# A change to a kernel

A Trainium2 kernel in Tile. Each change is traced through the code before it is run; then its result is given, and at the end why.

## The inputs

From the reference program:

~~~python
D_MODEL = 1024
BATCH = 1
SEQ = 512
DEPTH = 2
GRID_W = 64
CTX_LEN = 256
HEAD_DIM = 64
ROPE_BASE = 10000.0
EPS = 1e-6
NEG_INF = -1e30
ATTN_SCALE = HEAD_DIM ** -0.5
Q_BLOCK = 128
CHUNK = 128
A_GROUPS = 4
A_GROUP_DIM = 128
A_WIDTH = A_GROUPS * A_GROUP_DIM
B_HEADS = 4
B_QK_WIDTH = 2 * B_HEADS * HEAD_DIM
B_V_DIM = 2 * HEAD_DIM
B_V_WIDTH = B_HEADS * B_V_DIM
KV_START = 2 * A_WIDTH + B_QK_WIDTH
EVEN_IN = 2 * A_WIDTH + 2 * B_QK_WIDTH + B_V_WIDTH
EVEN_OUT = A_WIDTH + B_V_WIDTH
C_HEADS = 16
C_KV_HEADS = 4
C_GROUP = C_HEADS // C_KV_HEADS
WINDOW = 128
C_Q_WIDTH = C_HEADS * HEAD_DIM
C_KV_WIDTH = C_KV_HEADS * HEAD_DIM
C_IN = C_Q_WIDTH + 2 * C_KV_WIDTH
FFN_HIDDEN = ((8 * D_MODEL + 3 * 256 - 1) // (3 * 256)) * 256
N_EVEN = (DEPTH + 1) // 2
N_ODD = DEPTH // 2
N_MIXERS = 2
EXPAND = 2
D_INNER = EXPAND * D_MODEL
HG_HEAD_DIM = 128
HG_HEADS = D_INNER // HG_HEAD_DIM
HG_CHUNK = 32
N_HG_LAYERS = (DEPTH + 1) // 2
MLA_NOPE_DIM = 128
MLA_ROPE_DIM = 64
def setup_inputs(seed=0):
    out = dict(first_inputs(seed))
    for name, value in second_inputs(seed + 1).items():
        if name != "x":
            out[name + "_2"] = value
    return out
def setup_inputs(seed=0):
    import zlib
    import numpy as np
    out = dict(_drawn_inputs(seed))
    spreads = {}
    factors = {'norm1_g': 8.0,
     'norm2_g': 6.494,
     'sgu_b': 3.498,
     'diff_lq1': 200.0,
     'diff_lk1': 4.092,
     'diff_lq2': 4.177,
     'diff_subln_g': 8.0,
     'odd_sink': 8.0,
     'final_g': 2.7,
     'mla_qa_norm_2': 3.384,
     'ada_b_2': 3.043}
    for name, (base, spread) in spreads.items():
        noise = np.random.default_rng([zlib.crc32(name.encode()), seed]).standard_normal(out[name].shape)
        drawn = base * np.exp(spread * noise) if base else spread * noise
        out[name] = __import__('jax').numpy.asarray(drawn.astype(out[name].dtype))
    for name, factor in factors.items():
        out[name] = (out[name] * factor).astype(out[name].dtype)
    return out
~~~

## The kernel

This version passes the check below. Parts that the changes do not touch are left out, as marked.

~~~python
import math
from collections import deque
from contextlib import ExitStack
import numpy as np
import concourse.bass as bass
import concourse.tile as tile
from concourse import mybir
from concourse._compat import with_exitstack
F32 = mybir.dt.float32
F32R = mybir.dt.float32r
I32 = mybir.dt.int32
AF = mybir.ActivationFunctionType
# ... lines 13 to 15 left out
TL, TC = 512, 256
T = TL + TC
KD = D // 128
# ... lines 19 to 43 left out
class Norm:
    def __init__(self, groups):
        self.groups = groups
        self.acts = None
        self.hi = [0] * len(groups)
        self.lo = [0] * len(groups)
        self.stats = 0
class Kern:
    def __init__(self, tc, A, ctx):
        self.tc, self.A, self.nc = tc, A, tc.nc
        self.n = 0
        self.t = 0.0
        self.cp = ctx.enter_context(tc.tile_pool(name="cp", bufs=1))
        self.wp = ctx.enter_context(tc.tile_pool(name="wp", bufs=3))
        self.hp = ctx.enter_context(tc.tile_pool(name="hp", bufs=8))
        self.np = ctx.enter_context(tc.tile_pool(name="np", bufs=1))
        self.pp = ctx.enter_context(tc.tile_pool(name="pp", bufs=1, space=bass.MemoryType.PSUM))
        self.dp = ctx.enter_context(tc.tile_pool(name="dp", bufs=1, space=bass.MemoryType.DRAM))
        self.sb = None
        self.rp = tc.tile_pool(name="rp", bufs=1, side="right")
        self.rpool = self.rp.__enter__()
        self.cap = {"pj": 4, "sc": 4}
        self.live = {}
        self.banks = deque(range(8))
        self.own, self.cur = {}, None
        self.wq, self.wraw, self.wsp = deque(), deque(), deque()
        self.sides = []
        self.adone = [0, 0, 0, 0]
        self.hold = False
    def phase(self, name, **bufs):
        self.bufs = bufs
        return self.tc.tile_pool(name=name, bufs=1, reuse_waits="tile")
# ... lines 76 to 78 left out
    def tg(self, tag, shape, dt=F32, name=None):
        return self.sb.tile(shape, dt, tag=tag, bufs=self.bufs[tag], name=self.nm(name or tag))
    def t3(self, shape, dt=F32, name="t"):
        return self.tg("t3", shape, dt, name)
    def t2(self, shape, dt=F32, name="t2"):
        return self.tg("t2", shape, dt, name)
    def t6(self, shape, dt=F32, name="t6"):
        return self.tg("t6", shape, dt, name)
    def th(self, shape, dt=F32, name="h"):
        return self.hp.tile(shape, dt, tag="h", bufs=8, name=self.nm(name))
    def ac(self, shape=None, dt=F32, name="ac"):
        return self.np.tile(shape or [128, 2 * T], dt, tag="ac", bufs=8, name=self.nm(name))
    def ps(self, shape, tag="pj", key=None):
        b = self.banks.popleft()
        self.own.setdefault((key or self.cur, tag), deque()).append(b)
        return self.pp.tile(shape, F32, tag=f"b{b}", bufs=1, name=self.nm(tag))
# ... lines 95 to 100 left out
    def const(self, shape, name, dt=F32):
        return self.cp.tile(shape, dt, tag=name, name=name)
    def run(self, streams, filler=None, limit=3):
        pending, active = deque(streams), []
        fill = [filler, 0.0, None] if filler is not None else None
        while pending or active:
            self.background()
            while pending and len(active) < limit:
                active.append([pending.popleft(), self.t, None])
            for s in active:
                if s[2] is not None and s[2]():
                    s[2] = None
            pick = next((s for s in active if s[2] is None and s[1] <= self.t), None)
            if pick is None and fill is not None:
                if fill[2] is not None and fill[2]():
                    fill[2] = None
                if fill[2] is None and fill[1] <= self.t:
                    pick = fill
            if pick is None:
                cand = [s[1] for s in active + ([fill] if fill else []) + self.sides if s[2] is None]
                assert cand, "all streams wait"
                self.t = max(self.t, min(cand))
                self.background(True)
                continue
            w = self.step(pick)
            if w is StopIteration:
                if pick is fill:
                    fill = None
                else:
                    active.remove(pick)
            elif callable(w):
                pick[2] = w
            else:
                pick[1] = self.t + (w or 0.0)
        if fill is not None:
            self.run([fill[0]])
    def step(self, s):
        cur, self.cur = self.cur, id(s[0])
# ... lines 139 to 144 left out
    def side(self, gen):
        self.sides.append([gen, 0.0, None, 0.0])
# ... lines 147 to 161 left out
    def drain(self, gen):
# ... lines 163 to 167 left out
    def give(self, tag, n, key=None):
# ... lines 169 to 173 left out
    def until(cond):
        while not cond():
            yield cond
# ... lines 177 to 219 left out
    def split(self, x, shape, hi=None, lo=None, name="x"):
        if hi is None:
            hi = self.t3(shape, F32R, name + "h")
        if lo is None:
            lo = self.t3(shape, F32R, name + "l")
        self.nc.scalar.copy(hi, x)
        self.nc.vector.tensor_tensor(out=lo, in0=x, in1=hi.bitcast(F32), op=ALU.subtract)
        return hi, lo
    def want(self, *srcs):
        self.wq.extend(srcs)
    def _ahead(self, nraw, nsp):
# ... lines 231 to 236 left out
        while self.wraw and len(self.wsp) < nsp:
            src, v = self.wraw.popleft()
            a, b = src.shape[1:]
            hi = self.wp.tile([128, 1024], F32R, tag="wh", bufs=3, name=self.nm("wh"))[:, :a * b].rearrange("p (a b) -> p a b", b=b)
            lo = self.wp.tile([128, 1024], F32R, tag="wl", bufs=3, name=self.nm("wl"))[:, :a * b].rearrange("p (a b) -> p a b", b=b)
# ... lines 242 to 244 left out
    def weight(self, src):
        if not self.wsp:
            self._ahead(3, 1)
        got, hi, lo = self.wsp.popleft()
# ... lines 249 to 255 left out
    def proj(self, srcs, acts, evac, cols=BOTH):
# ... lines 257 to 260 left out
        for src in srcs:
            hi, lo = self.weight(src)
# ... lines 263 to 304 left out
    def proj_tok(self, srcs, acts, evac):
# ... lines 306 to 308 left out
        for t in range(6):
# ... lines 310 to 312 left out
            for k in range(8):
                ah, al = acts[k]
                hi, lo = ws[k // 4]
# ... lines 316 to 366 left out
    def norm(self, h, groups, l, gname, sc, sh, avail=None, gate=None, alloc=None, pre=None):
        nc = self.nc
        nm = Norm(groups)
        box = {}
        def consts():
            if "g" not in box:
                box["g"] = self.gain(gname, self.mod[l][:, 8 * sc:8 * sc + 8, :])
                box["sh"] = self.mod[l][:, 8 * sh:8 * sh + 8, :]
                if pre is not None:
                    gp = box["gp"] = self.const([128, 8, 1], self.nm("gp"))
                    nc.vector.tensor_tensor(out=gp, in0=box["g"][:, :, 0:1], in1=pre.unsqueeze(2), op=ALU.mult)
            return box["g"], box["sh"]
        def group(gi):
# ... lines 380 to 383 left out
            yield from self.until(lambda: nm.stats == gi)
            accs = [[], []] if two else [[]]
            for k in range(KD):
                if avail is not None:
                    yield from self.until(lambda: avail(gi, k))
# ... lines 389 to 399 left out
            if two:
                rs.append(self.rtile(n // 128))
# ... lines 402 to 408 left out
            if gate is not None:
                yield from self.until(gate)
            yield from self.until(lambda: self.adone[l] >= 8 * max(sc, sh) + 8)
# ... lines 412 to 416 left out
            gv = box["gp"][:, :, 0] if two else g[:, :, v]
            tp = [self.ps([128, n], "sc") for _ in range(2)]
            def low(k):
                hi, lo = (self.av(a, c0, c1) for a in nm.acts[k])
                nc.vector.scalar_tensor_tensor(out=lo, in0=tp[k % 2], scalar=shv[:, k, v:v + 1], in1=hi.bitcast(F32), op0=ALU.add, op1=ALU.subtract)
                nm.lo[gi] = k + 1
            for k in range(KD):
# ... lines 424 to 428 left out
                nm.hi[gi] = k + 1
# ... lines 430 to 444 left out
        for gi in range(len(groups)):
            self.side(group(gi))
# ... lines 447 to 454 left out
    def ada(self, first):
# ... lines 456 to 460 left out
        def load():
# ... lines 462 to 469 left out
            raws.append(raw)
# ... lines 471 to 473 left out
        for u in range(first, last):
# ... lines 475 to 478 left out
            yield from self.until(lambda: not self.hold)
# ... lines 480 to 495 left out
            nc.vector.tensor_reduce(out=o, in_=pt.rearrange("p m (j v) -> p m v j", v=32)[:, :, 0:2, :], axis=AX.X, op=ALU.add)
            bo, _ = SMALL[f"ada_b{l}"]
            b = self.small[:, bo + m:bo + m + 2].unsqueeze(2).to_broadcast([128, 2, 2])
            nc.vector.tensor_tensor(out=o, in0=o, in1=b, op=ALU.add)
# ... lines 500 to 503 left out
    def need(self, l, n):
        def wait():
            yield lambda: self.adone[l] >= n
        self.run([wait()])
    def gain(self, name, sc):
        g = self.const([128, 8, 2], self.nm("gain"))
        gb = self.sm(name).unsqueeze(2).to_broadcast([128, 8, 2])
# ... lines 511 to 525 stand in the diff
                v = 0 if c1 <= TL else 1
                self.nc.vector.scalar_tensor_tensor(out=h[k][:, c0:c1], in0=p, scalar=gate[:, k, v:v + 1], in1=h[k][:, c0:c1], op0=ALU.mult, op1=ALU.add)
        return evac
    def out_proj(self, w, acts, evac, groups, count):
        for gi, g in enumerate(groups):
            for k in range(KD):
                yield from self.proj(w(k), acts, evac(k, g), (g,))
                count[gi] = k + 1
# ... lines 534 to 542 left out
    def out_lead(self, w, acts, evac, groups, count):
# ... lines 544 to 546 left out
        for u in range(2):
            for m in range(4):
                hi, lo = self.weight(w[m][u])
                for kk in range(8):
                    k = 8 * u + kk
                    yield from self.until(lambda: acts[k] is not None)
                    ah, al = acts[k]
                    for i, (wt, a) in enumerate(((hi, ah), (hi, al), (lo, ah))):
# ... lines 555 to 560 left out
                if u:
                    evac(m, g)(ps[m])
                    count[0] = m + 1
                    self.give("pj", 1)
        for k in range(4, KD):
            yield from self.proj(w[k], acts, evac(k, g), (g,))
            count[0] = k + 1
        for gi, g in list(enumerate(groups))[1:]:
            for k in range(KD):
                yield from self.proj(w[k], acts, evac(k, g), (g,))
                count[gi] = k + 1
    BLOCKS = ((0, 5), (5, 10), (10, 16), (16, 22))
    def ffn_order(self, l):
        A = self.A
        win = [[A["ffn_in"][l, j, i] for i in range(2)] for j in range(KH)]
        wout = [[A["ffn_out"][l, m][:, j0:j1] for m in range(KD)] for j0, j1 in self.BLOCKS]
        seen = 0
        order = []
        for b, (j0, j1) in enumerate(self.BLOCKS):
# ... lines 580 to 583 left out
            order.extend(wout[b])
        return win, wout, order + wout[-1]
    def ffn(self, ws, nm, h, gate, cols, groups, count):
        nc = self.nc
        win, wout, _ = ws
# ... lines 589 to 591 left out
        def ev_g(j):
            def ev(*ps):
                s = sil[j] = self.tg("sil", [128, n])
# ... lines 595 to 597 left out
        def ev_u(j):
            def ev(*ps):
# ... lines 600 to 602 left out
                t = self.tg("hid", [128, 2, n], F32R)
                hid[j] = self.split(s, None, t[:, 0], t[:, 1])
            return ev
        seen = 0
        for b, (j0, j1) in enumerate(self.BLOCKS):
# ... lines 608 to 616 left out
            if b < len(self.BLOCKS) - 1:
                for k in range(KD):
                    yield from self.proj([wout[b][k]], acts, self.residual(h, gate, k, cols), cols)
            else:
                yield from self.out_proj(lambda k: [wout[b][k]], acts, lambda k, g: self.residual(h, gate, k, (g,)), groups, count)
    def softmax_exp(self, parts, scale):
# ... lines 623 to 632 left out
        yield sum(p.shape[1] for p, _ in parts) * 1.04 + 300
# ... lines 634 to 636 left out
        yield sum(p.shape[1] for p, _ in parts) * 0.85 + 600
        if n > 1:
            tot = self.tiny(1, "tot")
            nc.vector.tensor_tensor(out=tot, in0=sums[:, 0:1], in1=sums[:, 1:2], op=ALU.add)
# ... lines 641 to 651 left out
    def even_mixer(self, ws, nm, evac, groups, count):
        nc = self.nc
        tok, fm, wout, _ = ws
        self.sguw = self.table("sguw", [128, 4, 128])
        lam = self.const([128, 1], "lam")
        pr = self.wide(64, "pr")
        e = self.tiny(2, "le")
        for i, (q, k) in enumerate((("lq1", "lk1"), ("lq2", "lk2"))):
            nc.vector.tensor_tensor(out=pr, in0=self.sm(q), in1=self.sm(k), op=ALU.mult)
            nc.vector.tensor_reduce(out=e[:, i:i + 1], in_=pr, axis=AX.X, op=ALU.add)
# ... lines 662 to 670 left out
        def ev_u(pl, pc):
            t = self.tg("u", [128, T])
            nc.scalar.activation(t[:, :TL], pl, AF.Gelu)
            nc.scalar.activation(t[:, TL:], pc, AF.Gelu)
            u.append(t)
# ... lines 676 to 691 left out
            self.drain(self.proj([fm[m]], acts, ev_u))
        e2 = self.tiny(2, "le2")
        nc.scalar.activation(e2, e, AF.Exp)
# ... lines 695 to 711 stand in the diff
            pmL, pmC = self.ps([128, 4, 128]), self.ps([128, 2, 128])
            for n in range(6):
                pm = pmL[:, n] if n < 4 else pmC[:, n - 4]
# ... lines 715 to 717 left out
            for pm, n0, w in ((pmL, 0, 4), (pmC, 4, 2)):
                t = self.tg("rt", [128, 4, 128], name="cm")[:, :w]
                nc.vector.tensor_tensor(out=t, in0=pm, in1=bs.to_broadcast([128, w, 128]), op=ALU.add)
# ... lines 721 to 729 left out
        def ev_vv(t, pt):
            if t == 0:
                vv.append(self.t6([128, 6, 256], name="vv"))
            nc.scalar.copy(vv[-1][:, t], pt)
# ... lines 734 to 739 stand in the diff
            for gi, g in enumerate(groups):
                yield from self.until(lambda: all(a is not None for a in y[gi]))
                for k in range(KD):
                    yield from self.proj([wout[k]], y[gi], evac(k, g), ((0, g[1] - g[0]),))
                    count[gi] = k + 1
        return gen
    def pipeline(self, work, out):
        self.hold = True
        self.run([self.until(lambda: not any(self.live.values()))])
        cap = self.cap
        self.cap = {"pj": 1, "sc": 0}
        work.banks = [self.banks.popleft() for _ in range(7)]
        fill = [out(work.y), 0.0, None]
        def advance(n):
            for _ in range(n):
                self.background()
                if fill[2] is not None:
                    if not fill[2]():
                        return
                    fill[2] = None
                w = self.step(fill)
                if callable(w):
                    fill[2] = w
        work.order(advance)
        self.banks.extend(work.banks)
        self.cap = cap
        self.hold = False
        self.run([fill[0]])
# ... lines 768 to 771 left out
        out = [A["odd_out"][m] for m in range(KD)]
        return tok, fm, out, fm[8:] + tok + fm[:8] + out + out
    def odd_mixer(self, ws, nm, evac, groups, count):
        nc = self.nc
# ... lines 776 to 795 stand in the diff
        self.drain(self.first(fm[8:], nm, [ev_k, ev_k]))
        acts = nm.acts
        self.drain(self.proj_tok(tok, acts, ev_v))
# ... lines 799 to 805 stand in the diff
        tok = [[A["hg_tok"][p, i] for i in range(2)] for p in range(8)]
        out = [[A["hg_out"][m][:, 0:8], A["hg_out"][m][:, 8:16]] for m in range(KD)]
        order = []
        for h in range(16):
# ... lines 810 to 812 left out
            order.append(fm[h][3])
        return tok, fm, out, order + self.lead_order(out, 2)
    def hgrn(self, ws, nm, out):
# ... lines 816 to 828 left out
        nc.vector.tensor_scalar(out=om, in0=lb, scalar1=-1.0, scalar2=1.0, op0=ALU.mult, op1=ALU.add)
# ... lines 830 to 834 left out
        def ev_s(h, name):
            def ev(pl, pc):
                s = hd[h][name] = self.t3([128, T], name="h" + name)
                nc.scalar.activation(s[:, :TL], pl, AF.Sigmoid)
                nc.scalar.activation(s[:, TL:], pc, AF.Sigmoid)
                nc.vector.tensor_tensor(out=s[:, :TL], in0=s[:, :TL], in1=pl, op=ALU.mult)
                nc.vector.tensor_tensor(out=s[:, TL:], in0=s[:, TL:], in1=pc, op=ALU.mult)
            return ev
        def ev_f(h, d):
            def ev(pl, pc):
# ... lines 845 to 850 left out
                for sl, p in ((slice(0, TL), pl), (slice(TL, T), pc)):
                    nc.scalar.activation(f[:, sl], p, AF.Sigmoid)
                    nc.scalar.activation(kr[:, sl], p, AF.Sigmoid, scale=-1.0)
                nc.vector.tensor_scalar(out=f, in0=f, scalar1=ov, scalar2=lv, op0=ALU.mult, op1=ALU.add)
                nc.vector.tensor_scalar(out=kr, in0=kr, scalar1=ov, scalar2=None, op0=ALU.mult)
            return ev
        def ev_v(p):
            def ev(t, pt):
                if t == 0:
                    vp[p] = [self.t3([128, 3, 256], name="hv") for _ in range(2)]
# ... lines 861 to 893 left out
        def build():
            todo, there = deque(range(14)), deque()
            def load():
                if todo:
                    a = self.th([128, T], name="ha")
                    nc.sync.dma_start(out=a, in_=dram[todo.popleft()])
                    there.append(a)
            yield from self.until(lambda: stage["free"] >= BD[0])
            for _ in range(BD[0]):
                load()
            yield from self.until(lambda: "z" in stage)
            for h in range(16):
                if h >= 8:
                    yield from self.until(lambda: stage["free"] >= (14 if h < 11 else 15))
# ... lines 908 to 914 left out
                else:
                    t = [self.t3([128, T], F32R, "sp") for _ in range(2)]
                res[h] = self.split(a, None, t[0], t[1])
                load()
                yield 1100
        self.side(build())
        self.run([head(h) for h in range(16)], projections(), limit=2)
    def apv(self, v, off, dims):
        return bass.AP(tensor=v.tensor, offset=v.offset + off, ap=[list(v.ap[0])] + [list(d) for d in dims])
    def hgrn_head(self, e, vm):
# ... lines 925 to 927 left out
        ks = self.t3([128, T], name="ks")
        nc.vector.tensor_tensor(out=ks, in0=e["KR"][:, 0], in1=e["KR"][:, 1], op=ALU.add)
        for d in range(2):
            nc.vector.tensor_tensor(out=e["QP"][:, 1 - d], in0=q, in1=Pt[:, d], op=ALU.mult)
        dg = self.tg("dg", [128, 6, 32])
        sT = self.t3([128, 6, 128], name="sT")
# ... lines 934 to 949 left out
        for li, c in enumerate((1, 2, 4, 8, 16, 32, 64)):
# ... lines 951 to 958 left out
            if c <= 16:
                xc = self.t3([128, T], name="xc")
# ... lines 961 to 987 left out
            P2 = self.t3([128, 2, nb], name="P2")
# ... lines 989 to 1004 left out
        for d in range(2):
            od = orders[d]
            prev = None
            st = self.t3([128, 5, 128], name="hS")
            for i0 in (0, 3):
# ... lines 1010 to 1014 left out
                kt = self.tg("kt", [128, 3, 128])
# ... lines 1016 to 1022 left out
                for i, n in enumerate(ns):
# ... lines 1024 to 1026 left out
                    else:
                        nc.vector.scalar_tensor_tensor(out=s, in0=prev, scalar=P[:, d, n:n + 1], in1=pu[:, i], op0=ALU.mult, op1=ALU.add)
# ... lines 1029 to 1034 left out
        for n in range(6):
            out = po[n // 4][:, n % 4]
            ops = [(sT[:, n], vm[n])]
            for d in range(2):
                if (d, n) in S:
                    ops.append((e["QP"][:, 1 - d, n * 128:n * 128 + 128], S[d, n]))
# ... lines 1041 to 1043 left out
        on = self.t3([128, 6, 128], name="hon")
# ... lines 1045 to 1056 left out
        a = e["a"] = self.t3([128, T], name="hact")
# ... lines 1058 to 1081 left out
    def split2(self, a):
        return self.split(a, None, self.t2([128, TL], F32R, "sh"), self.t2([128, TL], F32R, "sl"))
    def mla(self, ws, nm, out):
        nc, A = self.nc, self.A
        wkv, wqa, wz, _, _ = ws
        kva = self.t3([128, T], name="kva")
        kp = self.t3([64, T], name="kp")
        def ev_kv(pl, pc):
            nc.scalar.copy(kva[:, :TL], pl)
            nc.vector.tensor_copy(kva[:, TL:], pc)
        def ev_kp(pl, pc):
# ... lines 1093 to 1099 stand in the diff
            nc.scalar.copy(qa[-1], pl)
        acts = None
        zt = {}
        used = [0]
        box = {}
        PTs = deque()
        def ev_z(h):
            def ev(pl):
                t = self.th([128, TL], name="z")
                zt[h] = t
                nc.vector.tensor_copy(t, pl)
# ... lines 1111 to 1114 left out
        def projections():
            yield from self.first(wkv, nm, [ev_kv, ev_kp])
            box["kv"] = True
# ... lines 1118 to 1122 left out
            box["z"] = True
            yield from out(res)
        def knorm():
            yield from self.until(lambda: "kv" in box)
            kn = self.t3([128, T], name="kn")
# ... lines 1128 to 1132 left out
            box["kn"] = self.split(kn, None, self.th([128, T], F32R, "knh"), self.th([128, T], F32R, "knl"))
            kt = box["kt"] = self.th([128, 6, 128], F32R, "kth"), self.th([128, 6, 128], F32R, "ktl")
            yield 1000
            for c0, w in ((0, 4), (4, 2)):
                yield from self.take("pj", 1)
                pT = self.ps([128, w, 128])
                for n in range(w):
                    self.tr(pT[:, n], kn[:, (c0 + n) * 128:(c0 + n + 1) * 128])
# ... lines 1141 to 1146 stand in the diff
            nc.scalar.copy(kp2[64:128], kp)
            for b in (0, 64):
                nc.vector.tensor_tensor(out=kpl[b:b + 64], in0=kp, in1=kp2[0:64].bitcast(F32), op=ALU.subtract)
            box["kp2"], box["kpl"] = kp2, kpl
        def qnorm():
            rb = yield from self.rms(qa, LAT, 256)
            qn = []
            for i in range(2):
                o, _ = SMALL["qan"]
                nc.vector.scalar_tensor_tensor(out=qa[i], in0=qa[i], scalar=self.small[:, o + i:o + i + 1], in1=rb, op0=ALU.mult, op1=ALU.mult)
                qn.append(self.split2(qa[i]))
            yield 1500
            self.give("sc", 1)
            box["qn"] = qn
        dram = [self.dp.tile([128, TL], F32, tag=f"mla{h}", name=f"mla{h}") for h in range(16)]
        pairs, heads, PT, cnt = {}, {}, {}, {}
        def pair(pr):
            yield from self.until(lambda: used[0] >= 2 * pr - 2 and (pr == 0 or pr - 1 in pairs))
            wi = self.tg("wi", [128, 1280])
            nc.sync.dma_start(out=wi, in_=A["mla_i"][pr])
            yield 3500
            M = []
            for i in range(2):
# ... lines 1170 to 1174 left out
                Mt = self.t2([128, 2, 2, 128], F32R, "M")
                yield 100
                M.append(self.split(pm, None, Mt[:, 0], Mt[:, 1]))
# ... lines 1178 to 1181 left out
            yield from self.until(lambda: "qn" in box)
            qn = box["qn"]
# ... lines 1184 to 1187 left out
                for i, (a, b) in enumerate(((wvh, qn[kt][0]), (wvh, qn[kt][1]), (wvl, qn[kt][0]))):
                    self.mm(pq, a[:, w], b, kt == 0 and i == 0, kt == 1 and i == 2)
            yield 100
            x = self.t2([128, TL], name="x")
# ... lines 1192 to 1199 stand in the diff
                nc.scalar.copy(q2[i][rows], x[rows])
                nc.vector.tensor_tensor(out=q2[i][other], in0=x[rows], in1=q2[i][rows].bitcast(F32), op=ALU.subtract)
            pairs[pr] = (M, wvh, wvl, q2)
        def prep(h):
            pr, i = h // 2, h % 2
            yield from self.until(lambda: pr in pairs and used[0] >= h - 1)
            mh, ml = pairs[pr][0][i]
            qn = box["qn"]
# ... lines 1208 to 1218 left out
        def unit(h, qb):
            pr, i = h // 2, h % 2
            yield from self.until(lambda: h in heads and "kp2" in box)
            qah, qal = heads[h]
            knh, knl = box["kn"]
            kp2, kpl = box["kp2"], box["kpl"]
            q2 = pairs[pr][3]
# ... lines 1226 to 1235 left out
            yield from self.until(lambda: free[0] > 0)
            free[0] -= 1
            P = self.t3([128, 6, 128], name="P")
# ... lines 1239 to 1247 left out
            key = h, qb // 2
            if key not in PT:
                PT[key] = None
                yield from self.until(lambda: len(PTs) > 1)
                PT[key] = PTs.popleft(), PTs.popleft()
            yield from self.until(lambda: PT[key] is not None)
            PTh, PTl = PT[key]
            cs = slice(qb % 2 * 128, qb % 2 * 128 + 128)
            for g in range(2):
# ... lines 1257 to 1263 left out
                self.split(pT, None, PTh[:, 3 * g:3 * g + 3, cs], PTl[:, 3 * g:3 * g + 3, cs])
                yield 900
                self.give("pj", 1)
            cnt[key] = cnt.get(key, 0) + 1
        def av(h, hf):
            pr, i = h // 2, h % 2
            key = h, hf
            yield from self.until(lambda: cnt.get(key) == 2)
            kth, ktl = box["kt"]
            PTh, PTl = PT[key]
            _, wvh, wvl, _ = pairs[pr]
# ... lines 1275 to 1279 left out
            PTs.extend(PT[key])
            yield 100
            ot = self.t2([128, 2, 256], F32R, "o")
            oh, ol = self.split(po, None, ot[:, 0], ot[:, 1])
            yield 800
            self.give("pj", 1)
            yield from self.until(lambda: h in zt and (h | 1) in zt)
# ... lines 1287 to 1302 left out
        for h in range(16):
            if h % 2 == 0 and h < 14:
                streams.append(pair(h // 2 + 1))
            if h < 15:
                streams.append(prep(h + 1))
            streams += [unit(h, 0), unit(h, 1), av(h, 0), unit(h, 2), unit(h, 3), av(h, 1)]
        res = [None] * 16
        def build():
            todo, there = deque(range(14)), deque()
            def load():
                if todo:
                    a = self.t2([128, TL], name="ma")
                    nc.sync.dma_start(out=a, in_=dram[todo.popleft()])
                    there.append(a)
            yield from self.until(lambda: "z" in box)
# ... lines 1318 to 1320 left out
            for h in range(16):
                if h >= 8:
                    yield from self.until(lambda: used[0] >= 16)
                a = zt[h] if h >= 14 else there.popleft()
                if h < 8:
                    t = self.ac(dt=F32R)
                    res[h] = self.split(a, None, t[:, :TL], t[:, TL:2 * TL])
# ... lines 1328 to 1331 left out
        self.side(build())
        self.run(streams, projections(), limit=LIM)
    def post(self, y, groups, l, gname, xsrc, avail, count, store=None, xtile=None):
        nc = self.nc
        box = {}
        def group(gi):
# ... lines 1338 to 1341 left out
            xs = []
            for k in range(KD):
                yield from self.until(lambda: avail(gi, k))
                if xtile is not None and k == KD // 2:
                    xs = xtile()
                    for j in range(KD):
                        nc.sync.dma_start(out=xs[j], in_=xsrc(j, c0, c1))
# ... lines 1349 to 1381 left out
class EvenAttention:
    def __init__(self, kern, q, k, vv, u, nlam, gsub, groups):
        self.K, self.nc = kern, kern.nc
        self.q, self.k, self.vv, self.u, self.nlam, self.gsub = q, k, vv, u, nlam, gsub
        self.groups = groups
        self.units = []
        for gi, (c0, c1) in enumerate(groups):
            bs = (c0 // 128, c0 // 128 + 1)
            for p in range(4):
                self.units += [(gi, p, bs)] if c0 >= TL else [(gi, p, (b,)) for b in bs]
        self.st = [dict() for _ in self.units]
        self.y = [[None] * 8 for _ in groups]
        self.yt = {}
        self.nsplit = [0] * len(groups)
        self.room = {}
        t = kern.ac()
        self.aT = [t[:, i * T:i * T + T].rearrange("p (n c) -> p n c", c=128) for i in range(2)]
    def bank(self, b, shape, name):
        return self.K.pp.tile(shape, F32, tag=f"b{self.banks[b]}", bufs=1, name=self.K.nm(name))
    def ytile(self, gi, kk):
        if gi == len(self.groups) - 1:
# ... lines 1403 to 1405 left out
            key = gi, n // 3
# ... lines 1407 to 1411 left out
        key = gi, kk // 4
        if key not in self.room:
            self.room[key] = self.K.ac([128, 3, 2, 256], F32R, "y")
        return self.room[key][:, kk % 4]
    def scores(self, i):
        K = self.K
# ... lines 1418 to 1421 left out
        if lat:
            s["seg"] = [[], []]
            for b0, sl in ((0, slice(0, TL)), (2, slice(TL, T))):
                ps = [self.bank(b0 + m, [128, sl.stop - sl.start], "s") for m in range(2)]
                for m in range(2):
                    K.mm(ps[m], self.q[p][rows[m], bs[0] * 128:bs[0] * 128 + 128], self.k[p][rows[m], sl], True, True)
                    s["seg"][m].append((ps[m], sl))
# ... lines 1429 to 1439 left out
        nc, K, s = self.nc, self.K, self.st[i]
# ... lines 1441 to 1455 left out
    def combine(self, i):
        nc, K, s = self.nc, self.K, self.st[i]
        nb = len(self.units[i][2])
        tot = s["sums"]
        if nb == 1:
            tot = K.tiny(2, "tot").rearrange("p (m j) -> p m j", j=1)
            nc.vector.tensor_tensor(out=tot, in0=s["sums"][:, :, 0:1], in1=s["sums"][:, :, 1:2], op=ALU.add)
# ... lines 1463 to 1470 left out
        for j in range(nb):
            p0, p1 = (s["P"][:, m, j * TC:j * TC + w] for m in range(2))
            nc.vector.scalar_tensor_tensor(out=p0, in0=p1, scalar=nl[:, j:j + 1], in1=p0, op0=ALU.mult, op1=ALU.add)
# ... lines 1474 to 1477 left out
        K, s = self.K, self.st[i]
# ... lines 1479 to 1492 left out
        K, s = self.K, self.st[i]
# ... lines 1494 to 1501 left out
        nc, K, s = self.nc, self.K, self.st[i]
# ... lines 1503 to 1509 left out
    def scaled(self, i):
        nc, K, s = self.nc, self.K, self.st[i]
        s["on"] = []
        for j, po in enumerate(s["po"]):
            on = K.tg("on", [128, 128])
# ... lines 1515 to 1518 left out
            s["on"].append(on)
    def back(self, i):
        K, s = self.K, self.st[i]
# ... lines 1522 to 1525 left out
    def result(self, i):
# ... lines 1527 to 1532 left out
        hi, lo = (y[:, a, c:c + 128 * len(bs)] for a in range(2))
        f = s["f"].rearrange("p n c -> p (n c)")
        nc.scalar.activation(hi, f, AF.Identity, scale=self.gsub)
        nc.vector.scalar_tensor_tensor(out=lo, in0=f, scalar=self.gsub, in1=hi.bitcast(F32), op0=ALU.mult, op1=ALU.subtract)
# ... lines 1537 to 1539 left out
    def split_u(self, gi):
        kk = self.nsplit[gi]
        if kk < 4:
            c0, c1 = self.groups[gi]
            y = self.ytile(gi, kk)
            self.y[gi][kk] = self.K.split(self.u[kk][:, c0:c1], None, y[:, 0], y[:, 1])
            self.nsplit[gi] += 1
    def order(self, fill):
        n = len(self.units)
        for i in range(n + 3):
            for step, d in ORDER:
# ... lines 1551 to 1555 left out
                        self.split_u(gi)
                elif 0 <= i - d < n:
                    if step[-1] in "01":
                        getattr(self, step[:-1])(i - d, int(step[-1]))
# ... lines 1560 to 1567 stand in the diff
            for pr in range(2):
                for j in range(4):
                    self.units += [(gi, pr, b, j) for b in ((0, 1), (2, 3))[gi]]
        self.st = [dict() for _ in self.units]
        self.y = [[None] * KD for _ in groups]
        self.yt = [[None] * KD for _ in groups]
        self.buf = [kern.ac()[:, :1280].rearrange("p (i n c) -> p i n c", i=2, c=128) for _ in range(4)]
    def bank(self, b, shape, name):
        return self.K.pp.tile(shape, F32, tag=f"b{self.banks[b]}", bufs=1, name=self.K.nm(name))
    def scores(self, i):
        K, s = self.K, self.st[i]
        gi, pr, b, j = self.units[i]
        t0 = s["t0"] = max(b - 1, 0)
# ... lines 1581 to 1586 stand in the diff
        parts = [("A", 0, 3, t0 * 128), ("B", 0, 2, TL)] if mid else [("A", 0, 2, TL), ("A", 2, 2, t0 * 128)]
        for w, o, n, k0 in parts:
            for m, (a, x) in enumerate(((0, 0), (0, 1), (1, 0))):
                for h in range(2):
                    rows = slice(64 * h, 64 * h + 64)
                    K.mm(s[w][h][:, o:o + n], self.q[c][a][rows, b * 128:b * 128 + 128], self.k[pr][x][rows, k0:k0 + 128 * n], m == 0 and o == 0, m == 2)
# ... lines 1593 to 1595 left out
    def maxima(self, i, h):
        nc, K, s = self.nc, self.K, self.st[i]
        _, pr, b, j = self.units[i]
        c = 4 * pr + j
        so, _ = SMALL["sink"]
        sink = K.small[:, so + 2 * c + h:so + 2 * c + h + 1]
        wm = K.wmask
        a = s["A"][h]
        for e, m in ((0, 0), (2, 1)) if s["mid"] else ((3, 1),) if b == 0 else ((2, 0),):
            nc.vector.tensor_tensor(out=a[:, e], in0=a[:, e], in1=wm[:, m], op=ALU.add)
# ... lines 1606 to 1616 left out
    def exps(self, i, h):
        nc, K, s = self.nc, self.K, self.st[i]
        _, pr, _, j = self.units[i]
        c = 4 * pr + j
# ... lines 1621 to 1627 left out
    def total(self, i):
        nc, K, s = self.nc, self.K, self.st[i]
        tot, sums = K.tiny(2, "tot"), s["sums"]
        if s["mid"]:
            nc.vector.tensor_reduce(out=tot, in_=sums, axis=AX.X, op=ALU.add)
        else:
            nc.vector.tensor_tensor(out=tot, in0=sums[:, :, 0], in1=sums[:, :, 2], op=ALU.add)
# ... lines 1635 to 1654 left out
    def values(self, i):
        K, s = self.K, self.st[i]
        _, pr, b, _ = self.units[i]
        x = K.ps([128, 2, 128], key=self)
# ... lines 1659 to 1661 left out
        for n, t in enumerate(s["keys"]):
            for h in range(2):
                K.mm(s["po"][64 * h:64 * h + 64], self.v[t // 3][:, t % 3, (2 * pr + h) * 64:(2 * pr + h) * 64 + 64], s["PT"][:, h, n], False, n == len(s["keys"]) - 1)
    def result(self, i):
        nc, K, s = self.nc, self.K, self.st[i]
        gi, pr, b, j = self.units[i]
        c = 4 * pr + j
# ... lines 1669 to 1672 left out
        if self.yt[gi][c] is None:
            n = 3 if c < 6 else 2
            t = K.ac([128, 3, 2, 256], F32R, "y") if n == 3 else K.tg("yy", [128, 2, 2, 256], F32R, "y")
# ... lines 1676 to 1679 left out
        K.split(o, None, y[:, 0, sl], y[:, 1, sl])
# ... lines 1681 to 1684 left out
        K = self.K
# ... lines 1686 to 1704 left out
             ("maxima1", 0), ("copies2", 1), ("exps1", 0), ("values", 1), ("result", 1), ("fill", 1))
ORDER = (("scores", 0), ("combine", 1), ("result", 3), ("stats", 2), ("transposes", 1), ("maxima0", 0), ("copies", 1), ("exps0", 0), ("scaled", 2),
         ("maxima1", 0), ("exps1", 0), ("fill", 2), ("back", 2), ("values", 1), ("split_u", 0), ("fill", 3))
EW = (0, 0, 0)
# ... lines 1709 to 1714 stand in the diff
AL = 4
PHASES = ("L0a", "L0b", "L1a", "L1b", "F", "H", "M")
@with_exitstack
def net(ctx, tc, A, phases=PHASES):
    nc = tc.nc
    K = Kern(tc, A, ctx)
    K.load_consts()
    h = [K.th([128, T], name="h") for _ in range(KD)]
    K.pace = 20000
    K.cv = [K.silu_c("cv1"), K.silu_c("cv2")]
    K.mod = [K.const([128, n, 2], f"mod{l}") for l, n in enumerate((48, 48, 24, 24))]
    K.xd = K.dp.tile([KD, 128, TL], F32, tag="xd", name="xd")
    K.xd2 = K.dp.tile([KD, 128, TL], F32, tag="xd2", name="xd2")
    K.side(K.ada(K.ADA[{"L0a": 0, "L0b": 0, "L1a": 1, "L1b": 1, "F": 2, "M": 3}[phases[0]]]))
# ... lines 1729 to 1739 left out
    def done(count):
        return lambda gi, k: count[gi] > k
    def resid(l, i):
        return lambda k, g: K.residual(h, K.mod[l][:, 8 * i:8 * i + 8, :], k, (g,))
    def copy_to(y):
        def evac(k, g):
# ... lines 1746 to 1750 left out
        return evac
# ... lines 1752 to 1756 left out
    if "L0a" in phases:
        count = [0, 0, 0]
        nxt = None
        K.pace = 9000
        with K.phase("e", t6=6, u=4, rt=5, sguw=1, on=2) as K.sb:
            nxt = K.norm(h, G3, 0, "n2g0", 4, 3, done(count), gate=lambda: count[1] == KD) if "L0b" in phases else None
            K.even_mixer(w["L0a"], nm, resid(0, 2), G3, count)
        K.pace = 20000
# ... lines 1765 to 1767 left out
    if "L0b" in phases:
        count1 = [0, 0]
        with K.phase("f0", hid=7, sil=3) as K.sb:
            nxt = K.norm(h, BOTH, 1, "n1g1", 1, 0, done(count1)) if "L1a" in phases else None
            K.need(0, 48)
            K.drain(K.ffn(w["L0b"], nm, h, K.mod[0][:, 40:48, :], BOTH, BOTH, count1))
        nm = nxt
    if start("L1a"):
# ... lines 1776 to 1782 stand in the diff
    if start("L1b"):
        nm = K.norm(h, HALVES, 1, "n2g1", 4, 3)
    count3 = [KD, 0, 0]
# ... lines 1786 to 1789 left out
    if "L1b" in phases:
        with K.phase("f1", hid=7, sil=3) as K.sb:
# ... lines 1792 to 1798 left out
    if "H" in phases:
        with K.phase("hg", t6=6, t3=8, dg=2, kt=1, hgm=1) as K.sb:
# ... lines 1801 to 1809 left out
            if nxt is None:
                K.run([K.until(lambda: count5[1] == KD)])
# ... lines 1812 to 1816 left out
    if "M" in phases:
        K.need(3, 24)
        K.rp.__exit__(None, None, None)
        with K.phase("m", t3=4, t6=2, t2=22, wi=1) as K.sb:
            y2 = [None] * KD
            count6, count7 = [0, 0], [0, 0]
            K.post(y2, HALVES, 3, "post1", lambda k, c0, c1: K.xd2[k][:, c0:c1], done(count6), count7,
                   lambda k, c0, c1: nc.sync.dma_start(out=A["out"][k][:, c0:c1], in_=y2[k][:, c0:c1]),
                   lambda: [t[:, i * 256:i * 256 + 256] for t in [K.t2([128, TL], name="xr") for _ in range(KD // 2)] for i in range(2)])
            K.mla(w["M"], nm, lambda acts: K.out_lead(w["M"][3], acts, copy_to(y2), HALVES, count6))
            K.run([K.until(lambda: count7[1] == KD)])
# ... lines 1828 to 1832 left out
class _Tail:
    def __init__(self, count):
        self.count = count
    def __setitem__(self, i, v):
        self.count[i + 1] = v
def _prep(x):
# ... lines 1839 to 1853 left out
    qh = [kv * 4 + g for pr in range(2) for g in range(4) for kv in (2 * pr, 2 * pr + 1)]
# ... lines 1855 to 1877 left out
    A["wmask"] = C(np.stack([np.where(ki >= qi, 0.0, NEG), np.where(ki <= qi, 0.0, NEG)], 1).astype(np.float32))
# ... lines 1879 to 1914 left out
_INS = ["hT", "c2T", "small", "ident", "cos", "sin", "wmask", "hgm", "sguw", "ada", "even_fm", "even_tok", "even_out", "ffn_in", "ffn_out",
# ... lines 1916 to 1927 left out
    for i, (shape, dtype) in enumerate(_OUTS):
# ... lines 1929 to 1934 left out
~~~

## The check

Each version is built for the chip and then run in the instruction-level simulator with its race detector on. The run must end, and the outputs must be finite and agree with the reference within bounds. A version can fail by a data race, a semaphore race, a deadlock, NaN or inf, wrong values, a read of memory that it has not written, or a refusal by the build. The simulator fills memory that was never written with NaN and refuses most reads of bytes that still belong to an earlier tile. Tile gives a tile its slot at its first write; tiles of one tag take their slots in the order in which the code first writes them, while other ready work may be reordered; a deadlock over slots is found when the kernel is built.

## Change 1, to the kernel above

~~~diff
--- before.py
+++ after.py
@@ -511,15 +511,22 @@
         self.nc.vector.tensor_scalar(out=g, in0=sc, scalar1=1.0, scalar2=None, op0=ALU.add)
         self.nc.vector.tensor_tensor(out=g, in0=g, in1=gb, op=ALU.mult)
         return g
+    def swap(self, x, xs):
+        for b in range(x.shape[0] // 32):
+            s = b ^ 1
+            self.nc.sync.dma_start(out=xs[32 * b:32 * b + 32], in_=x[32 * s:32 * s + 32])
     def rope(self, out, x, xs):
         nc = self.nc
         p = x.shape[0]
-        for b in range(p // 32):
-            s = b ^ 1
-            nc.sync.dma_start(out=xs[32 * b:32 * b + 32], in_=x[32 * s:32 * s + 32])
         nc.vector.tensor_tensor(out=xs[:p], in0=xs[:p], in1=self.sin[:p], op=ALU.mult)
         nc.vector.tensor_tensor(out=x, in0=x, in1=self.cos[:p], op=ALU.mult)
         nc.vector.tensor_tensor(out=out, in0=x, in1=xs[:p], op=ALU.add)
+    def later(self, x, xs, f):
+        self.swap(x, xs)
+        def gen():
+            yield RL, RL
+            f()
+        self.side(gen())
     def residual(self, h, gate, k, cols):
         def evac(*ps):
             for p, (c0, c1) in zip(ps, cols):
@@ -695,17 +702,20 @@
         nc.vector.scalar_tensor_tensor(out=lam, in0=e2[:, 0:1], scalar=LAM_INIT, in1=e2[:, 1:2], op0=ALU.add, op1=ALU.subtract)
         nc.vector.tensor_scalar(out=nlam, in0=lam, scalar1=-1.0, scalar2=None, op0=ALU.mult)
         q, k = [], []
-        cur = []
+        cur, turned = [], []
         def ev_qk(dst):
             def ev(pl, pc):
                 if len(dst) % 2 == 0:
                     cur[:] = [self.t6([128, 2, T], name="qk")]
                 d = cur[0][:, len(dst) % 2]
                 dst.append(d)
-                x = self.tg("rt", [128, TL])
+                x, xs = self.tg("rt", [128, TL]), self.tg("rt", [128, TL])
                 nc.scalar.copy(x, pl)
                 nc.scalar.copy(d[:, TL:], pc)
-                self.rope(d[:, :TL], x, self.tg("rt", [128, TL]))
+                def turn():
+                    self.rope(d[:, :TL], x, xs)
+                    turned.append(d)
+                self.later(x, xs, turn)
             return ev
         def chunk_mlp(g):
             yield from self.take("pj", 2)
@@ -734,6 +744,7 @@
         for gi in range(2):
             self.drain(self.proj_tok(tok[2 + gi], acts, ev_vv))
         self.need(0, 24)
+        self.run([self.until(lambda: len(turned) == 8)])
         self.pipeline(EvenAttention(self, q, k, vv, u, nlam, gsub, groups), self.group_out(wout, evac, groups, count))
     def group_out(self, wout, evac, groups, count):
         def gen(y):
@@ -776,20 +787,24 @@
         tok, fm, wout, _ = ws
         self.wmask = self.table("wmask", [128, 2, 128])
         k, q = [], []
-        def turned(pl):
+        ready = set()
+        def turned(pl, key, hi, lo):
             t = self.tg("yy", [128, 2, TL])
             nc.scalar.copy(t[:, 0], pl)
-            self.rope(t[:, 0], t[:, 0], t[:, 1])
-            return t[:, 0]
+            def turn():
+                self.rope(t[:, 0], t[:, 0], t[:, 1])
+                self.split(t[:, 0], None, hi, lo)
+                ready.add(key)
+            self.later(t[:, 0], t[:, 1], turn)
         def ev_k(pl, pc):
             hi, lo = self.t3([128, T], F32R, "kh"), self.t3([128, T], F32R, "kl")
             k.append((hi, lo))
             self.split(pc, None, hi[:, TL:], lo[:, TL:])
-            self.split(turned(pl), None, hi[:, :TL], lo[:, :TL])
+            turned(pl, ("k", len(k) - 1), hi[:, :TL], lo[:, :TL])
         def ev_q(pl):
             t = self.tg("q", [128, 2, TL], F32R)
             q.append((t[:, 0], t[:, 1]))
-            self.split(turned(pl), None, *q[-1])
+            turned(pl, ("q", len(q) - 1), *q[-1])
         v = [self.t3([128, 3, 256], name="v") for _ in range(2)]
         def ev_v(t, pt):
             nc.scalar.copy(v[t // 3][:, t % 3], pt)
@@ -799,7 +814,7 @@
         for m in range(8):
             self.drain(self.proj([fm[m]], acts, ev_q, (LAT,)))
         self.need(1, 24)
-        self.pipeline(OddAttention(self, q, k, v, groups), self.group_out(wout, evac, groups, count))
+        self.pipeline(OddAttention(self, q, k, v, groups, ready), self.group_out(wout, evac, groups, count))
     def hg_order(self):
         A = self.A
         fm = [[A["hg_fm"][h, i] for i in range(4)] for h in range(16)]
@@ -1093,7 +1108,11 @@
             x = self.t2([64, TL], name="x")
             nc.scalar.copy(x, pl[0:64])
             nc.vector.tensor_copy(kp[:, TL:], pc[0:64])
-            self.rope(kp[:, :TL], x, self.t2([64, TL], name="xs"))
+            xs = self.t2([64, TL], name="xs")
+            def turn():
+                self.rope(kp[:, :TL], x, xs)
+                box["kp"] = True
+            self.later(x, xs, turn)
         qa = []
         def ev_qa(pl):
             qa.append(self.t2([128, TL], name="qa"))
@@ -1141,6 +1160,7 @@
                 self.split(pT, None, kt[0][:, c0:c0 + w], kt[1][:, c0:c0 + w])
                 yield 1000
                 self.give("pj", 1)
+            yield from self.until(lambda: "kp" in box)
             kp2 = self.th([128, T], F32R, "kp2")
             kpl = self.th([128, T], F32R, "kpl")
             nc.scalar.copy(kp2[0:64], kp)
@@ -1192,8 +1212,11 @@
             nc.scalar.copy(x, pq)
             yield 900
             self.give("pj", 1)
-            self.rope(x, x, self.t2([128, TL], name="xs"))
-            yield 4000
+            xs = self.t2([128, TL], name="xs")
+            self.swap(x, xs)
+            yield RL
+            self.rope(x, x, xs)
+            yield 1800
             q2 = [self.t2([128, TL], F32R, "q2") for _ in range(2)]
             for i in range(2):
                 rows, other = slice(64 * i, 64 * i + 64), slice(64 - 64 * i, 128 - 64 * i)
@@ -1560,8 +1583,8 @@
                     else:
                         getattr(self, step)(i - d)
 class OddAttention:
-    def __init__(self, kern, q, k, v, groups):
-        self.K, self.nc = kern, kern.nc
+    def __init__(self, kern, q, k, v, groups, ready):
+        self.K, self.nc, self.ready = kern, kern.nc, ready
         self.q, self.k, self.v = q, k, v
         self.units = []
         for gi in range(len(groups)):
@@ -1581,6 +1604,7 @@
         mid = s["mid"] = 0 < b < 3
         s["keys"] = [t0, t0 + 1, t0 + 2, 4, 5] if mid else [4, 5, t0, t0 + 1]
         c = 4 * pr + j
+        K.run([K.until(lambda: self.ready >= {("q", c), ("k", pr)})])
         n = 3 if mid else 4
         s["A"] = [self.bank(2 * (i % 2) + h, [128, n, 128], "s") for h in range(2)]
         s["B"] = [self.bank(4 + h, [128, 2, 128], "s") for h in range(2)] if mid else None
@@ -1709,6 +1733,7 @@
 LIM = 8
 NP = (800, 0)
 AH = 2
+RL = 3500
 PP = (800, 200)
 BD = (6, 4)
 AK = 7
@@ -1776,7 +1801,7 @@
         nm = K.norm(h, BOTH, 1, "n1g1", 1, 0)
     if "L1a" in phases:
         count2 = [0, 0]
-        with K.phase("o", t3=6, q=8, yy=2, wmask=1) as K.sb:
+        with K.phase("o", t3=6, q=8, yy=3, wmask=1) as K.sb:
             nxt = K.norm(h, HALVES, 1, "n2g1", 4, 3, done(count2), gate=lambda: count2[1] > 0) if "L1b" in phases else None
             K.odd_mixer(w["L1a"], nm, resid(1, 2), HALVES, count2)
         nm = nxt
~~~

### Trace

1. The hunks, in order.
- `swap`/`rope`/`later`: the quadrant-swap DMAs move out of `rope`. `later` issues them at once and defers the three vector ops to a side generator that yields `RL, RL`.
- `ev_qk`: both `rt` tiles are taken first, and the rope into `d[:, :TL]` is deferred. Tags `rt` (5) and `t6` (6).
- `even_mixer`: waits for `len(turned) == 8` before the pipeline.
- `odd_mixer.turned`: rope and split are deferred, with a `ready` set. Tags `yy`, `t3`, `q`.
- `OddAttention` receives `ready`.
- `ev_kp`: the rope into `kp[:, :TL]` is deferred and sets `box["kp"]`. Tag `t2`.
- `knorm`: waits for `"kp"`.
- `pair`: swap, `yield RL`, rope, `yield 1800`.
- `OddAttention.scores`: a nested `K.run` on `ready`.
- `RL = 3500`; `yy` goes from 2 to 3 buffers.

2. Instructions and operands. `swap` loops over `x.shape[0] // 32`, which is 4 blocks for 128 partitions (0↔1, 2↔3) and 2 for the 64-partition `kp` case. These are plain SBUF-to-SBUF DMAs on `nc.sync`. `xs` is fully written by `swap` before `rope` reads `xs[:p]`. All three callers of `later` and `pair` call `swap` before `rope`. The vector ops have both inputs starting at partition 0. No new instruction type appears.

3. The `yield RL, RL` protocol. `run` computes `self.t + (w or 0.0)`, which would fail on a tuple, but `gen` goes only to `self.sides`. Side entries have four fields, `[gen, 0.0, None, 0.0]`, against three for streams, and the constants `NP = (800, 0)` and `PP = (800, 200)` are pairs. The four fields agree with a pair being a valid yield for a side. The body of `background` is left out.

4. Does a PSUM read move? In `ev_qk`, `nc.scalar.copy(x, pl)` and `copy(d[:, TL:], pc)` stay inside the evacuation. In `turned`, `copy(t[:, 0], pl)` stays. In `ev_kp` both copies stay. The deferred closures touch only SBUF, so bank release timing is unchanged.

5. Closure binding. `d`, `x`, `xs`, `t`, `hi`, `lo` and `key` are locals of each call, so each `turn` keeps its own tiles. `("k", len(k) - 1)` is evaluated after `k.append`, giving keys 0 and 1. The q keys are 0..7. In `scores`, `c = 4 * pr + j` runs 0..7 and `pr` runs 0..1, which matches. The lambda's `c` and `pr` are consumed inside the same call.

6. Even-layer readers of q and k. The count: 4 heads give `self.q[p]` and `self.k[p]` for p in 0..3, so 8 calls of `ev`, which matches `len(turned) == 8`. The wait comes before `EvenAttention(...)` is constructed and before `pipeline`. Every `K.mm` on `q[p]` or `k[p]` is therefore traced after the rope write of `d[:, :TL]`. The tile's first write is `d[:, TL:]`, which stays immediate, so the slot order of `t6` is unchanged.

7. Tag `rt`, 5 slots: can deferred readers close a slot cycle?
- Trip 0 writes x0 and xs0 (2 live).
- Trip 1 writes x1 and xs1 (4 live, if turn 0 has not yet been traced).
- Before trip 2, `chunk_mlp(0)` writes two `cm` tiles; the second needs a released slot, such as that of x0 or xs0, which rope 0 releases.
- Of the trips' work, rope 0 depends only on copy 0 and swap 0, both traced before the copies and swap of trip 2.
- Tile allocates slots at scheduling and may reorder other ready work, so the vector engine can run rope 0 while the second `cm` waits.
- A cycle would need rope 0 tied behind an instruction that itself waits for an `rt` slot. The order of first writes within one tag makes no such tie here. Rope 0 writes `xs`, `x` and `d`, all of them already first-written.
- `chunk_mlp` also takes `rt` (`cm`), first written by the vector engine from `pm`. If it waits for a slot, pending ropes remain ready and free one.
- Trip 7 is drained by the wait of step 6.

No cycle forms. How many turns are pending depends on how `K.t` advances in `proj`, which is left out.

8. Tag `yy`, 3 slots.
- k0, k1 and q0..q7 take ten tiles in order. Tile n+3 needs a released slot, such as that of tile n, which its rope and split release.
- For k, the split writes `hi[:, :TL]` of `t3` tiles already first-written by `self.split(pc, None, hi[:, TL:], lo[:, TL:])`. `t3` holds 4 k tiles and 2 v tiles, 6 of 6, as before.
- For q, the first write of the `q` tile moves into `turn`. There are eight tiles and `q=8`, so none waits for a slot.
- Turns are queued in order with equal delay, and each depends only on work traced before it, such as earlier copies, swaps and turns.
- `result` also takes `yy` for c ≥ 6. By then `scores` has required `("q", c)`. Any turn still pending is independent of attention and frees its slot.

This tag closes too.

9. Space. One more `yy` slot is `[128, 2, 512]` fp32, 4096 bytes per partition. The `y` tile `[128, 2, 2, 256]` is the same size. Phase "o" holds t3 6×3072 = 18432, q 8×4096 = 32768, yy 3×4096 = 12288 and wmask 1024, 64512 bytes in all. Phase "hg" holds at least t6 6×6144 = 36864 plus t3 8×3072 = 24576, which is 61440, plus `dg`, `kt` and `hgm`. At 768 bytes each for `dg` and 1536 for `kt` that reaches 64512 before `hgm`. Both phases run before `K.rp.__exit__`, so phase "o" fits within a size the kernel already allocates. The full total cannot be formed from the printed lines.

10. The nested run inside `scores`. It executes during `pipeline`, with `hold = True` and seven banks removed.
- `run` calls `background()`. With the stream waiting, `cand` includes every side whose `s[2] is None`, so a pending turn advances `self.t` and then runs.
- Could the assertion "all streams wait" fire? Only if `ready` lacks a key while no side is timed. Each missing key has a live timed generator.
- Sides that step here, such as `ada` (held) and the norm (waiting on `avail`), also step under `advance`'s `background()`.
- `self.need(1, 24)` and the wait at the head of `pipeline` can only make turns run earlier.
- Scores for unit 0 need q0 and k0. The last units need q7 and k1. Every `K.mm` on q or k follows the wait line.

11. Pool lifetime. Could a turn run after its phase closes? Phase "e" waits for 8 turns, phase "o" requires all ten keys across its units, and phase "m" waits in `knorm`. All complete inside their `with` blocks.

12. MLA.
- `box["kv"] = True` is now set before `kp[:, :TL]` is written. The printed readers of `kp` are the copies to `kp2` and the subtract into `kpl`, all after `until(lambda: "kp" in box)`.
- `unit` waits on `"kp2" in box`, which is set last.
- x and xs of `ev_kp` are first written at once and live somewhat longer among 22 `t2` slots. Their release depends only on the rope.
- In `pair`, `xs` is allocated at the same place as before, and `q2` reads `x` after `rope`. The two live tiles span 3500 + 1800 of modelled time, against 4000 before.

Ordering holds on each of these.

13. Weighing. No printed line shows a reader traced ahead of its deferred writer, a slot cycle or an illegal operand. The riskiest new access is the score matmul reading `self.q[c]` and `self.k[pr]`, closed by `K.run([K.until(lambda: self.ready >= {("q", c), ("k", pr)})])`. The remaining possibilities are schedule-dependent slot pressure on `rt` or `t2` (deadlock), then space for the third `yy` slot. Neither follows from the printed code. The forecast is a pass.

Verdict before the run: it passes the check (chance of passing: 80 in 100).

### Result

The version passed the check.

## Why change 1 passed

A near version read memory that it had not written, or went out of bounds:

~~~text
RuntimeError: Attempt to read data for sbuf tensor xs_4409_29116 (id: 3046) accessed memory that's potentially conflicting with
  - sp_4167_27527 (line 80, id: 2843)
~~~

From that version to this one:

~~~diff
--- before.py
+++ after.py
@@ -1213,6 +1213,9 @@
             yield 900
             self.give("pj", 1)
-            self.rope(x, x, self.t2([128, TL], name="xs"))
-            yield 4000
+            xs = self.t2([128, TL], name="xs")
+            self.swap(x, xs)
+            yield RL
+            self.rope(x, x, xs)
+            yield 1800
             q2 = [self.t2([128, TL], F32R, "q2") for _ in range(2)]
             for i in range(2):
~~~

The change takes the quadrant-swap DMAs out of `rope`. Its first line, `tensor_tensor(out=xs[:p], in0=xs[:p], in1=self.sin[:p], ...)`, now reads `xs` with no writer inside `rope`. Every caller must therefore fill `xs` first. `ev_qk`, `turned` and `ev_kp` do so through `later`, which opens with `self.swap(x, xs)`.

`pair` calls `rope` directly, so it is the easiest caller to miss. The line that keeps it right is `self.swap(x, xs)` ahead of `self.rope(x, x, xs)`. With 128 partitions, four DMAs of 32 partitions together write all of `xs`.

The near version kept `self.rope(x, x, self.t2([128, TL], name="xs"))`. That call was safe in the original kernel because `rope` then held the DMAs. Without them, the first access to the new tile is a read. The message shows this: a read of `xs_4409_29116` conflicts with `sp_4167_27527`. `sp` is the name of tiles in `hgrn`'s `build`, from an earlier phase. The `xs` is `pair`'s: only that hunk differs, and the other printed tile named `xs`, in `ev_kp`, is filled by `later`.

The deciding rule comes from the check and the message: most reads of bytes that still belong to an earlier tile are refused, and this one was. The deferred ropes are ordered before their readers by the code's waits on `len(turned) == 8`, `ready` and `"kp" in box`. No run without those waits is shown, and the check runs in the simulator, not on a chip.

The trace in hindsight. The forecast was right. Step 2 decided it by checking that `pair` and the callers of `later` swap before `rope`. Step 13 named the score matmul as riskiest, while the near failure lay in `pair`.

Step 12 is false in "The two live tiles span 3500 + 1800 … against 4000 before". That holds for `x`; `xs` is last read in `rope`, so it spans 3500, against no yield before.

Step 3 rested on the unprinted `background`, steps 6 and 7 on unprinted callers and pacing, and step 9 guessed 6144 bytes for `t6` in "hg". The pass settles the tuple yield, the slot cycles on `rt`, `yy` and `t2`, and space for `yy=3`.

To carry over. When a change moves the write of a scratch tile out of a helper, list every call of that helper, including direct ones that bypass the new wrapper, and confirm that each writes the whole tile before the helper's first read. When the helper's work is also deferred, find the wait in front of each reader of its output.
